# Attention pipeline of both layers: value products one turn later, with new tables for projection steps and query and activation turns

A Trainium2 kernel in raw Bass, reviewed for correctness before it was run.

## The reference

~~~python
import jax, jax.numpy as jnp
from jax import lax
import numpy as np
D_MODEL = 1024
BATCH = 1
SEQ = 512
DEPTH = 2
N_MIXERS = 2
HEAD_DIM = 64
N_Q_HEADS = D_MODEL // HEAD_DIM
N_KV_HEADS = N_Q_HEADS // 4
GROUP = N_Q_HEADS // N_KV_HEADS
ROT_DIM = HEAD_DIM // 4
ROPE_THETA = 500000.0
WINDOW = 128
BLOCK = 128
IDX_HEADS = 8
IDX_DIM = 64
IDX_ROT_DIM = IDX_DIM // 4
TOPK_MAX = 256
D_FF = 4 * D_MODEL
EPS = 1e-6
N_A = (DEPTH + 1) // 2
N_B = DEPTH // 2
QD = N_Q_HEADS * HEAD_DIM
KVD = N_KV_HEADS * HEAD_DIM
A_IN = QD + 2 * KVD
B_SPLITS = [QD, QD + KVD, QD + 2 * KVD, QD + 2 * KVD + IDX_HEADS * IDX_DIM,
            QD + 2 * KVD + IDX_HEADS * IDX_DIM + IDX_DIM]
B_IN = B_SPLITS[-1] + IDX_HEADS
kernel_name = "hybrid_swa_sink_dsa_trunk"
def rmsnorm(x, g):
    xf = x.astype(jnp.float32)
    y = xf * lax.rsqrt(jnp.mean(xf * xf, axis=-1, keepdims=True) + EPS)
    return (y * g.astype(jnp.float32)).astype(x.dtype)
def partial_rope(x, pos, rot_dim):
    inv = ROPE_THETA ** (-jnp.arange(0, rot_dim, 2, dtype=jnp.float32) / rot_dim)
    ang = pos.astype(jnp.float32)[..., None] * inv
    cos = jnp.cos(ang)[:, :, None, :]
    sin = jnp.sin(ang)[:, :, None, :]
    half = rot_dim // 2
    x1 = x[..., :half].astype(jnp.float32)
    x2 = x[..., half:rot_dim].astype(jnp.float32)
    rot = jnp.concatenate([x1 * cos - x2 * sin, x2 * cos + x1 * sin], axis=-1)
    return jnp.concatenate([rot.astype(x.dtype), x[..., rot_dim:]], axis=-1)
def sliding_window_sink_attention(h, pos, w_in, w_out, sinks):
    B, S, _ = h.shape
    nb = S // BLOCK
    proj = h @ w_in
    q, k, v = jnp.split(proj, [QD, QD + KVD], axis=-1)
    q = partial_rope(q.reshape(B, S, N_Q_HEADS, HEAD_DIM), pos, ROT_DIM)
    k = partial_rope(k.reshape(B, S, N_KV_HEADS, HEAD_DIM), pos, ROT_DIM)
    qb = q.reshape(B, nb, BLOCK, N_KV_HEADS, GROUP, HEAD_DIM)
    kb = k.reshape(B, nb, BLOCK, N_KV_HEADS, HEAD_DIM)
    vb = v.reshape(B, nb, BLOCK, N_KV_HEADS, HEAD_DIM)
    def with_prev(t):
        prev = jnp.concatenate([jnp.zeros_like(t[:, :1]), t[:, :-1]], axis=1)
        return jnp.concatenate([prev, t], axis=2)
    kk, vv = with_prev(kb), with_prev(vb)
    scores = jnp.einsum('bnqhgd,bnkhd->bnhgqk', qb, kk).astype(jnp.float32) * (HEAD_DIM ** -0.5)
    r = jnp.arange(BLOCK)[:, None] + BLOCK
    c = jnp.arange(2 * BLOCK)[None, :]
    diff = r - c
    within = (diff >= 0) & (diff < WINDOW)
    blk = jnp.arange(nb)[:, None, None]
    valid = within[None] & ((blk > 0) | (c[None] >= BLOCK))
    scores = jnp.where(valid[None, :, None, None], scores, -jnp.inf)
    sink = sinks.astype(jnp.float32).reshape(1, 1, N_KV_HEADS, GROUP, 1, 1)
    m = jnp.maximum(jnp.max(scores, axis=-1, keepdims=True), sink)
    p = jnp.exp(scores - m)
    probs = p / (jnp.sum(p, axis=-1, keepdims=True) + jnp.exp(sink - m))
    out = jnp.einsum('bnhgqk,bnkhd->bnqhgd', probs.astype(vv.dtype), vv)
    return out.reshape(B, S, QD) @ w_out
def dsa_sparse_attention(h, pos, w_in, w_out):
    B, S, _ = h.shape
    nb = S // BLOCK
    n_sel = min(TOPK_MAX, S // 4)
    proj = h @ w_in
    q, k, v, qi, ki, wi = jnp.split(proj, B_SPLITS, axis=-1)
    q = partial_rope(q.reshape(B, S, N_Q_HEADS, HEAD_DIM), pos, ROT_DIM)
    k = partial_rope(k.reshape(B, S, N_KV_HEADS, HEAD_DIM), pos, ROT_DIM)
    v = v.reshape(B, S, N_KV_HEADS, HEAD_DIM)
    qi = partial_rope(qi.reshape(B, S, IDX_HEADS, IDX_DIM), pos, IDX_ROT_DIM)
    ki = partial_rope(ki.reshape(B, S, 1, IDX_DIM), pos, IDX_ROT_DIM)[:, :, 0]
    wi = wi * ((IDX_HEADS ** -0.5) * (IDX_DIM ** -0.5))
    qb = jnp.moveaxis(q.reshape(B, nb, BLOCK, N_KV_HEADS, GROUP, HEAD_DIM), 1, 0)
    qib = jnp.moveaxis(qi.reshape(B, nb, BLOCK, IDX_HEADS, IDX_DIM), 1, 0)
    wib = jnp.moveaxis(wi.reshape(B, nb, BLOCK, IDX_HEADS), 1, 0)
    key_pos = jnp.arange(S)
    def block(args):
        q_blk, qi_blk, wi_blk, i = args
        t = i * BLOCK + jnp.arange(BLOCK)
        logits = jnp.einsum('bthd,bsd->bths', qi_blk, ki).astype(jnp.float32)
        score = jnp.einsum('bths,bth->bts', jax.nn.relu(logits), wi_blk.astype(jnp.float32))
        score = jnp.where(key_pos[None, None, :] <= t[None, :, None], score, -jnp.inf)
        _, idx = lax.top_k(score, n_sel)
        sel_ok = idx <= t[None, :, None]
        k_sel = jax.vmap(lambda kb_, ib_: kb_[ib_])(k, idx)
        v_sel = jax.vmap(lambda vb_, ib_: vb_[ib_])(v, idx)
        s = jnp.einsum('bthgd,btkhd->bhgtk', q_blk, k_sel).astype(jnp.float32) * (HEAD_DIM ** -0.5)
        s = jnp.where(sel_ok[:, None, None], s, -jnp.inf)
        pr = jax.nn.softmax(s, axis=-1)
        return jnp.einsum('bhgtk,btkhd->bthgd', pr.astype(v_sel.dtype), v_sel)
    outs = lax.map(block, (qb, qib, wib, jnp.arange(nb)))
    out = jnp.moveaxis(outs, 0, 1).reshape(B, S, QD)
    return out @ w_out
def squared_relu_mlp(h, w_up, w_down):
    a = jax.nn.relu(h @ w_up)
    return (a * a) @ w_down
def setup_inputs(seed: int = 0) -> dict:
    key = jax.random.key(seed)
    ks = jax.random.split(key, 10)
    f32 = jnp.float32
    x = jax.random.normal(ks[0], (BATCH, SEQ, D_MODEL), f32)
    positions = jnp.broadcast_to(jnp.arange(SEQ, dtype=jnp.int32)[None, :], (BATCH, SEQ))
    norm_gains = 1.0 + 0.05 * jax.random.normal(ks[1], (DEPTH, 4, D_MODEL), f32)
    w_mlp_up = jax.random.normal(ks[2], (DEPTH, D_MODEL, D_FF), f32) * D_MODEL ** -0.5
    w_mlp_down = jax.random.normal(ks[3], (DEPTH, D_FF, D_MODEL), f32) * D_FF ** -0.5
    a_w_in = jax.random.normal(ks[4], (N_A, D_MODEL, A_IN), f32) * D_MODEL ** -0.5
    a_w_out = jax.random.normal(ks[5], (N_A, QD, D_MODEL), f32) * QD ** -0.5
    a_sinks = 0.5 * jax.random.normal(ks[6], (N_A, N_Q_HEADS), f32)
    b_w_in = jax.random.normal(ks[7], (N_B, D_MODEL, B_IN), f32) * D_MODEL ** -0.5
    b_w_out = jax.random.normal(ks[8], (N_B, QD, D_MODEL), f32) * QD ** -0.5
    return {"x": x, "positions": positions, "norm_gains": norm_gains,
            "w_mlp_up": w_mlp_up, "w_mlp_down": w_mlp_down,
            "a_w_in": a_w_in, "a_w_out": a_w_out, "a_sinks": a_sinks,
            "b_w_in": b_w_in, "b_w_out": b_w_out}
def reference(x, positions, norm_gains, w_mlp_up, w_mlp_down, a_w_in, a_w_out, a_sinks, b_w_in, b_w_out):
    ia = 0
    ib = 0
    for layer in range(DEPTH):
        g = norm_gains[layer]
        hn = rmsnorm(x, g[0])
        if layer % N_MIXERS == 0:
            mix = sliding_window_sink_attention(hn, positions, a_w_in[ia], a_w_out[ia], a_sinks[ia])
            ia += 1
        else:
            mix = dsa_sparse_attention(hn, positions, b_w_in[ib], b_w_out[ib])
            ib += 1
        x = x + rmsnorm(mix, g[1])
        hn = rmsnorm(x, g[2])
        x = x + rmsnorm(squared_relu_mlp(hn, w_mlp_up[layer], w_mlp_down[layer]), g[3])
    return x
_drawn_inputs = setup_inputs
def setup_inputs(seed=0):
    import zlib
    import numpy as np
    out = dict(_drawn_inputs(seed))
    spreads = {}
    factors = {'a_sinks': 2.935}
    for name, (base, spread) in spreads.items():
        noise = np.random.default_rng([zlib.crc32(name.encode()), seed]).standard_normal(out[name].shape)
        drawn = base * np.exp(spread * noise) if base else spread * noise
        out[name] = __import__('jax').numpy.asarray(drawn.astype(out[name].dtype))
    for name, factor in factors.items():
        out[name] = (out[name] * factor).astype(out[name].dtype)
    return out
~~~

## The kernel before

This version passed the check below.

Parts that the change does not touch are left out, as marked.

~~~python
import concourse.bass as bass
from concourse import mybir
from contextlib import ExitStack
P = 128
D, SEQ, DEPTH = 1024, 512, 2
NH, NKV, HD = 16, 4, 64
GROUP = NH // NKV
FF = 4 * D
IDX_HEADS, IDX_DIM = 8, 64
TOPK = min(256, SEQ // 4)
EPS = 1e-6
KT = D // P
NB = SEQ // P
QD, KVD = NH * HD, NKV * HD
SCALE = HD ** -0.5
IDX_SCALE = IDX_HEADS ** -0.5 * IDX_DIM ** -0.5
ROT, HALF_ROT = HD // 4, HD // 8
NEG = -1.0e30
TAKEN = -3.0e38
UNIT = 4 * 512
QUARTERS = 4
HID = FF // QUARTERS // P
UPS, PARTS, LAST = 4, 7, QUARTERS - 1
LAYER_TILES = 8 * QUARTERS + 8
KI_COLS = IDX_DIM + IDX_HEADS
PI = 3.141592653589793
TWO_PI_PARTS = (6.25, 0.033203125, 2 * PI - 6.25 - 0.033203125)
ROUND = 12582912.0
PI_IN = 3.1415925
TRIG_OPS = 11
HALF = SEQ // 2
HALVES = (slice(0, HALF), slice(HALF, SEQ))
EVERY = slice(0, SEQ)
U = {"in0": 0, "out0": 6, "mlp0": 10, "qi": 51, "ki": 53, "in1": 54, "out1": 60, "mlp1": 64}
FIRSTS = {"in0": 0, "out0": 3, "mlp0": 5, "qi": 15, "ki": 16, "in1": 16, "out1": 19, "mlp1": 21}
PRODUCTS = (("A11", "B11"), ("S1", "T1"), ("S2", "T2"), ("S4", "B22"), ("A12", "B21"), ("S3", "T3"), ("A22", "T4"))
A_PLACE = (0, 1, 2, 3, 0, 1, 2)
S_ORDER = (("S1", 0), ("S2", 0), ("S1", 1), ("S2", 1), ("S4", 0), ("S4", 1))
T_ORDERED = ("T1", "T2", "T4")
PHASE = (("part", 0), ("up", 0), ("part", 1), ("up", 1), ("part", 2), ("up", 2), ("part", 3), ("part", 4), ("up", 3), ("part", 5),
         ("part", 6))
def up_unit(layer, q, n):
    u0 = U[f"mlp{layer}"]
    return u0 + n if q == 0 else u0 + UPS + len(PHASE) * (q - 1) + PHASE.index(("up", n))
def part_unit(layer, q, i):
    return U[f"mlp{layer}"] + UPS + len(PHASE) * q + PHASE.index(("part", i))
def down_unit(layer, n):
    return U[f"mlp{layer}"] + UPS + len(PHASE) * LAST + n
def mlp_role(layer, u):
    n = u - U[f"mlp{layer}"]
    if n < UPS:
        return "up", 0, n
    q, n = divmod(n - UPS, len(PHASE))
    if q == LAST:
        return "down", LAST, n
    what, n = PHASE[n]
    return what, q + (what == "up"), n
B_PLACE = {"B12": 0, "T1": 1, "B21": 0, "T4": 0, "B11": 1, "T2": 1, "B22": 2, "T3": 3}
DOWN_PLACE = (2, 1, 3, 0)
def raw_loads():
    order = [(u, u % 2) for u in range(2, U["mlp0"])]
    for layer in range(DEPTH):
        order += [(up_unit(layer, 0, n), n % 2) for n in range(UPS)]
        order += [((layer, 0, "B22"), 2), (up_unit(layer, 1, 0), 4), ((layer, 0, "B12"), 0), ((layer, 0, "B11"), 1)]
        for q in range(LAST):
            n = q + 1
            order += [(up_unit(layer, n, 1), 4), ((layer, q, "B21"), 0), (up_unit(layer, n, 2), 4), (up_unit(layer, n, 3), 4)]
            if n < LAST:
                order += [((layer, n, "B22"), 2), ((layer, n, "B11"), 1), (up_unit(layer, n + 1, 0), 4), ((layer, n, "B12"), 0)]
            else:
                order += [(down_unit(layer, m), DOWN_PLACE[m]) for m in range(4)]
        if not layer:
            order += [(U["qi"], 1), (U["qi"] + 1, 0), (U["ki"], 1)]
            order += [(u, u % 2) for u in range(U["in1"], U["mlp1"])]
    count, loads = [0] * 5, {}
    for key, place in order:
        count[place] += 1
        loads[key] = (place, count[place])
    return loads
RAW = raw_loads()
PAIRS = (((0, 0), (0, 1), (0, 2), (1, 0), (1, 1), (1, 2), (0, 3), (1, 3)),
         ((0, 0), (1, 0), (0, 1), (1, 1), (0, 2), (1, 2), (0, 3), (1, 3)))
TURNS = 16
PT_PLACES = 8
PROB_PLACES = 3
def turn(layer, n):
    p, i = PAIRS[layer][n // 2]
    return p, i, n % 2
def key_blocks(layer, i):
    return list(range(i + 1)) if layer else list(range(max(0, i - 1), i + 1))
PT_AT = [0]
for _l in range(DEPTH):
    for _n in range(TURNS):
        PT_AT.append(PT_AT[-1] + len(key_blocks(_l, turn(_l, _n)[1])))
def pt_of(layer, n):
    return range(PT_AT[16 * layer + n], PT_AT[16 * layer + n + 1])
FILL_IN = (12, 20)
FILL = ({-1: (0, 1), 0: (2, 3), 1: (4,), 2: (5,), 3: (6,), 4: (7,), 5: (8,), 6: (9,), 7: (10,), 8: (11,),
         9: (12,), 10: (13, 14), 11: (15, 16), 12: (17, 18), 13: (19,), 14: (20,), 15: (21,)},
        {0: (0,), 1: (1,), 3: (2,), 4: (3,), 5: (4,), 6: (5,), 7: (6,), 8: (7,), 10: (8,), 11: (9,), 12: (10,), 13: (11,),
         14: (12,), 15: (13,)})
Q_TURN = ({-1: ((1, 0), (1, 1)), 1: ((1, 2),), 2: ((1, 3),), 4: ((2, 0),), 5: ((2, 1),), 8: ((2, 2),), 9: ((2, 3),)},
          {-1: ((2, 0),), 0: ((2, 1),), 4: ((2, 2),), 5: ((2, 3),)})
H_TURN = ({13: (0,), 15: (1,)}, {10: (0,), 15: (1,)})
SPLITS = ({-1: (4,), 1: (5,), 6: (6,), 8: (7,), 9: (8,), 10: (9,)}, {1: (60,), 4: (61,), 5: (62,), 6: (63,)})
NEXT_SLOT = (5, 6, 7)
COPIES_FIRST = (7,)
POOL_UNITS = (60, 61, 62, 63)
FILL_OUT = (12, 4)
def in_step(layer, s):
    return s // 8, (s % 4) // 2, 2 * ((s % 8) // 4) + s % 2
def q_no(layer, c, j):
    return 4 * (c - 1) + j if not layer else 7 + 4 * c + j
def d_no(layer, what, a, j):
    if not layer:
        return 4 * a + j if what == "in" else 12 + 2 * j + a
    if what == "ki":
        return 22
    if what == "qi":
        return 19 + j + (j >= 3)
    return 24 + 4 * a + j if what == "in" else 36 + 2 * j + a
def t_order(layer):
    if not layer:
        order = [("h", 0, 0, 0), ("h", 0, 0, 1), ("h", 0, 1, 0), ("h", 0, 1, 1),
                 ("h", 0, 2, 0), ("h", 0, 2, 1), ("h", 0, 3, 0), ("h", 0, 3, 1),
                 ("k", 0), ("k", 1), ("k", 2), ("k", 3)]
    else:
        order = [("h", 2, j, h) for j in range(NB) for h in range(2)]
        order += [("q", 8), ("q", 9), ("ki_tok",), ("ki_back",), ("q", 10), ("k", 4), ("k", 5), ("k", 6)]
        order += [("k", 7), ("q", 11), ("q", 12), ("q", 13), ("q", 14)]
    for n in range(-1, 17):
        pts = [("pt", K) for K in pt_of(layer, n - 1)] if 0 <= n - 1 < TURNS else []
        order += pts[:2]
        order += [("q", q_no(layer, c, j)) for c, j in Q_TURN[layer].get(n, ())]
        order += [("h", 2 * layer + 1, j, h) for j in H_TURN[layer].get(n, ()) for h in range(2)]
        order += pts[2:]
    turned = [j for js in H_TURN[layer].values() for j in js]
    order += [("h", 2 * layer + 1, j, h) for j in range(NB) if j not in turned for h in range(2)]
    return order
T_ORDER = (t_order(0), t_order(1))
def t_bank(layer, use):
    return 2 + 4 * layer + T_ORDER[layer].index(use) % 2
# ... lines 143 to 158 left out
def hybrid_trunk(nc, x, positions, gains, w_up, w_down, a_in, a_out, sinks, b_in, b_out, consts, out):
    f32, f32r, i32 = mybir.dt.float32, mybir.dt.float32r, mybir.dt.int32
    ALU, ACT = mybir.AluOpType, mybir.ActivationFunctionType
    ctx = ExitStack()
    with ctx:
# ... lines 164 to 174 left out
        def sem(name):
            return ctx.enter_context(nc.semaphore(name))
        X = sb("X", [NB, D])
# ... lines 178 to 210 left out
        G = sb("G", [D])
# ... lines 212 to 225 left out
        banks = [ctx.enter_context(nc.psum_tensor(f"bank{i}", [P, 512], f32)) for i in range(8)]
# ... lines 227 to 402 left out
        def halves(w):
            return (t.rearrange("p (k n) -> p k n", k=4) for t in w)
        def width(layer, i):
            return len(key_blocks(layer, i)) * P
        NORMS = {1: (0, 1), 2: (0, 3), 3: (1, 1), 4: (1, 3)}
        def pair_of(layer, p, i):
# ... lines 409 to 537 left out
        def _(pool):
# ... lines 539 to 541 left out
            pool.wait_ge(setup_g, 3)
            nc.gpsimd.affine_select(out=band[:, 0:P], in_=band[:, 0:P], compare_op=ALU.is_gt, fill=NEG, base=0,
                                    pattern=[[1, P]], channel_multiplier=-1).then_inc(setup_g, 1)
            nc.gpsimd.affine_select(out=band[:, P:2 * P], in_=band[:, P:2 * P], compare_op=ALU.is_ge, fill=NEG, base=0,
                                    pattern=[[-1, P]], channel_multiplier=1).then_inc(setup_g, 1)
            n_rope, ropes, roped = [0], {}, []
# ... lines 548 to 581 left out
            def normed(layer, n):
                N = 16 * layer + n
                W = width(layer, turn(layer, n)[1])
# ... lines 585 to 609 left out
            def put_sinks(n):
                p, i, rh = turn(0, n)
                W = width(0, i)
                if n >= 3:
# ... lines 614 to 625 left out
            for layer in range(DEPTH):
# ... lines 627 to 652 left out
                for n in range(-1, 17):
                    if not layer and n + 1 < TURNS:
                        put_sinks(n + 1)
                    if 0 <= n < TURNS:
                        normed(layer, n)
                    for j in pending:
                        rstd_y(norm, j)
                    pending = []
                    for u in SPLITS[layer].get(n - 1, ()):
                        if u in POOL_UNITS:
                            split_low(u)
                    for s in FILL[layer].get(n, ()):
                        if s < FILL_OUT[layer]:
                            c, h, j = in_step(layer, FILL_IN[layer] + s)
# ... lines 667 to 682 left out
        def _(act):
# ... lines 684 to 692 left out
            def split(u):
# ... lines 694 to 700 left out
                elif u != 2:
                    act.wait_ge(*w_spent(w_before(u)))
                if name[:3] == "out" or name[:3] == "mlp" and mlp_role(layer, u)[0] == "down":
                    last = nc.scalar.activation(w_h, whole, ACT.Copy)
                elif name == "ki":
# ... lines 706 to 768 left out
                                         ACT.Copy, scale=rs_x[:, j:j + 1]).then_inc(q_out, 1)
            def k_high(layer, j):
                act.wait_ge(k_t, 4 * layer + j + 1)
                nc.scalar.activation(k_hi[:, :, blk(j)], banks[t_bank(layer, ("k", 4 * layer + j))][:, 0:256].rearrange(
                    "p (a n) -> p a n", a=2), ACT.Copy).then_inc(k_hi_done, 1)
            def q_high(layer, qn):
                act.wait_ge(q_t, qn + 1)
                nc.scalar.activation(q_place(q_reg(layer)[0], layer, qn), banks[t_bank(layer, ("q", qn))][:].rearrange(
                    "p (r n) -> p r n", r=4), ACT.Copy).then_inc(q_hi_done, 1)
            def relued(X_):
                W = (X_ // 8 + 2) * P
                act.wait_ge(idx_ready, X_ + 1)
                if X_ >= 2:
                    act.wait_ge(idx_acc, X_ - 1)
                nc.scalar.activation(relu[:, X_ % 2, 0:W], banks[idx_bank(X_)][:, 0:W], ACT.Relu).then_inc(idx_relu, 1)
            def expo(layer, n, c):
                N = 16 * layer + n
                W = width(layer, turn(layer, n)[1])
                act.wait_ge(s_masked, 4 * N + (0, 2, 1, 3)[c] + 1)
                if not layer:
                    act.wait_ge(sink_put, N + 1)
                    W += 1
                v = probs[:, N % 3, c, 0:W]
                nc.scalar.activation(v, v, ACT.Exp, bias=neg_max[:, N % 3, c:c + 1], scale=-1.0,
                                     accum_out=row_sum[:, N % 3, c:c + 1]).then_inc(exp_done, 1)
            def pt_copy(layer, K):
                act.wait_ge(pt_ready, K + 1)
                if K >= PT_PLACES:
                    act.wait_ge(pv_done, K - PT_PLACES + 1)
                nc.scalar.activation(pt[:, K % PT_PLACES, :], banks[t_bank(layer, ("pt", K))][:], ACT.Copy).then_inc(pt_out, 1)
            def o_high(layer, pair):
                p, i = PAIRS[layer][pair]
                act.wait_ge(pv_done, PT_AT[16 * layer + 2 * pair + 2])
                nc.scalar.activation(q_reg(layer)[0][:, 4 * p:4 * p + 4, blk(i)], banks[o_bank(layer, pair)][:].rearrange(
                    "p (r n) -> p r n", r=4), ACT.Copy).then_inc(o_hi_done, 1)
            def attention(layer):
                norm = 2 * layer + 1
                for n in range(-1, 17):
                    if n >= 3 and n % 2:
                        o_high(layer, (n - 2) // 2)
                    Ks = list(pt_of(layer, n - 1)) if 0 <= n - 1 < TURNS else []
                    if n == -1:
                        for c, j in Q_TURN[layer][n]:
                            q_high(layer, q_no(layer, c, j))
                        for u in SPLITS[layer].get(n, ()):
                            split(u)
                    if n == 0 and not layer:
                        q_scaled(0, 1, 2)
                    for K in Ks[:2]:
                        pt_copy(layer, K)
                    for u in SPLITS[layer].get(n - 1, ()) if n > 0 else ():
                        if u in COPIES_FIRST:
                            split(u)
                    for c, j in Q_TURN[layer].get(n, ()) if n >= 0 else ():
                        q_high(layer, q_no(layer, c, j))
                    for j in H_TURN[layer].get(n, ()):
                        high(norm, j)
                    if n + 1 < TURNS:
                        expo(layer, n + 1, 0)
                        expo(layer, n + 1, 2)
                    for K in Ks[2:]:
                        pt_copy(layer, K)
                    if n + 1 < TURNS:
                        expo(layer, n + 1, 1)
                        expo(layer, n + 1, 3)
                    for s in FILL[layer].get(n, ()):
                        if s < FILL_OUT[layer]:
                            c, h, j = in_step(layer, FILL_IN[layer] + s)
                            if h and (layer, n, j) != (0, 0, 2):
                                q_scaled(layer, c, j)
                        else:
                            j, c, h = (s - FILL_OUT[layer]) // 4, (s - FILL_OUT[layer]) % 4 // 2, s % 2
                            if h:
                                y_square(norm, j, c)
                    for u in SPLITS[layer].get(n, ()) if n >= 0 else ():
                        if u not in COPIES_FIRST:
                            split(u)
                o_high(layer, 7)
                y_square(norm, 2, 1)
            def relu_tile(layer, q, t):
                act.wait_ge(tile_done, tile_no(layer, q, t) + 1)
                if t >= 2 or q:
                    act.wait_ge(tile_out, tile_no(layer, q, t - 2) + 1)
                nc.scalar.activation(tmp[:, t % 2, :], banks[hid_bank(layer, q, t)][:], ACT.Relu).then_inc(relu_done, 1)
            def a_high(layer, q, i, a):
                name, m = PRODUCTS[i][0], A_PLACE[i]
                if name[0] == "S":
                    act.wait_ge(*s_of(layer, q, name, a))
                else:
                    act.wait_ge(tile_out, tile_no(layer, q, a if i == 0 and q == 0 else 2 * a + 1 if i == 0 else 7) + 1)
                if i >= 4:
                    act.wait_ge(*part_used(layer, q, i - 4, a))
                elif q:
                    act.wait_ge(*part_used(layer, q - 1, (4, 5, 6, 3)[i], 1))
                nc.scalar.activation(hid[layer][m][0][:, 2 * a:2 * a + 2, :], a_of(name, a), ACT.Copy).then_inc(a_hi_done, 1)
            def b_high(layer, q, i, a):
                name = PRODUCTS[i][1]
                u = part_unit(layer, q, i)
                if name[0] == "T":
                    act.wait_ge(*t_of(layer, q, name, a))
                else:
                    act.wait_ge(*loaded((layer, q, name)))
                act.wait_ge(*row_free(u, 2 * a + 1))
                nc.scalar.activation(half_of(w_hi[:, u % 2, :], a), b_of(name, a), ACT.Copy).then_inc(b_hi_done, 1)
# ... lines 873 to 1066 left out
        def _(dve):
# ... lines 1068 to 1073 left out
            def split(u):
# ... lines 1075 to 1078 left out
                dve.wait_ge(w_hi_done, hi_no(u))
                if name[:3] == "out" or name[:3] == "mlp" and mlp_role(layer, u)[0] == "down":
                    last = nc.vector.tensor_tensor(w_l, whole, w_h.bitcast(f32), ALU.subtract)
                elif name == "ki":
# ... lines 1083 to 1139 left out
                    dve.wait_ge(yg_done, 4 * norm - 4 + (j + 1 if (norm, j) != (4, 3) else 0))
                    if (norm, j) == (4, 3):
                        dve.wait_ge(yg_last_done, 1)
                    parts = (y_of(j, 0), yg[:, j % 2, :])
                for c, v in enumerate(parts):
                    xv = X[:, j, 512 * c:512 * c + 512]
                    nc.vector.scalar_tensor_tensor(out=xv, in0=v, scalar=rs_y[:, j:j + 1], in1=xv, op0=ALU.mult,
                                                   op1=ALU.add).then_inc(x_new, 1)
            def masked(layer, n, es):
                N = 16 * layer + n
                p, i, rh = turn(layer, n)
                W = width(layer, i)
                mask = own if i == 0 else score[:, i - 1, 0:W] if layer else band[:]
                if es[0] == 0 and (n >= 3 or layer):
                    dve.wait_ge(pt_ready, PT_AT[N - 2])
                for e in es:
                    rr, a = e // 2, e % 2
                    c = 2 * a + rr
                    h = 8 * p + 4 * a + 2 * rh + rr
                    dve.wait_ge(s_ready, 4 * N + (4 if W <= 256 else e + 1))
                    src = banks[s_bank(layer, a)][:, 256 * rr:256 * rr + W] if W <= 256 else banks[s_bank(layer, a)][:, 0:W]
                    nc.vector.tensor_tensor_reduce(out=probs[:, N % 3, c, 0:W], in0=src, in1=mask, scale=-SCALE,
                                                   scalar=ceiling if layer else neg_sink[:, h:h + 1],
                                                   op0=ALU.add, op1=ALU.min, accum_out=neg_max[:, N % 3, c:c + 1]).then_inc(s_masked, 1)
            def inverse(layer, n):
                N = 16 * layer + n
                dve.wait_ge(exp_done, 4 * N + 4)
                nc.vector.reciprocal(inv_sum[:, N % 3, :], row_sum[:, N % 3, :]).then_inc(inv_done, 1)
            def o_low(layer, pair):
                p, i = PAIRS[layer][pair]
                hi, lo = (t[:, 4 * p:4 * p + 4, blk(i)] for t in q_reg(layer))
                dve.wait_ge(o_hi_done, 8 * layer + pair + 1)
                nc.vector.tensor_tensor(lo, banks[o_bank(layer, pair)][:].rearrange("p (r n) -> p r n", r=4),
                                        hi.bitcast(f32), ALU.subtract).then_inc(o_lo_done, 1)
            def attention(layer, others):
                norm = 2 * layer + 1
                pending = []
                for n in range(-1, 17):
                    if n >= 3 and n % 2:
                        o_low(layer, (n - 2) // 2)
                    if n == -1:
                        for c, j in Q_TURN[layer][n]:
                            q_low(layer, q_no(layer, c, j))
                    for j in pending:
                        mean_square(norm, j)
                    first = (0, 1, 2, 3) if n + 1 < TURNS and width(layer, turn(layer, n + 1)[1]) <= 256 else (0, 1)
                    if n + 1 < TURNS:
                        masked(layer, n + 1, first)
                    for c, j in Q_TURN[layer].get(n, ()) if n >= 0 else ():
                        q_low(layer, q_no(layer, c, j))
                    for j in H_TURN[layer].get(n, ()):
                        low(norm, j)
                    if n + 1 < TURNS and len(first) == 2:
                        others(n, 0)
                        masked(layer, n + 1, (2, 3))
                        others(n, 1)
                    for u in SPLITS[layer].get(n - 1, ()) if n > 0 else ():
                        if u in NEXT_SLOT:
                            split(u)
                    for j in pending:
                        x_update(norm, j)
                    pending = []
                    for s in FILL[layer].get(n, ()):
                        if s >= FILL_OUT[layer]:
                            j, c, h = (s - FILL_OUT[layer]) // 4, (s - FILL_OUT[layer]) % 4 // 2, s % 2
                            if h:
                                out_gained(layer, j, c)
                            if h and c:
                                pending.append(j)
                    if n == -1 and not layer:
                        split(4)
                    if n + 1 < TURNS:
                        inverse(layer, n + 1)
                    for u in SPLITS[layer].get(n, ()) if n >= 0 else ():
                        if u not in POOL_UNITS and u not in NEXT_SLOT:
                            split(u)
                    others(n, 2)
                o_low(layer, 7)
                out_gained(layer, 2, 1)
                mean_square(norm, 2)
                split(U[f"mlp{layer}"])
                x_update(norm, 2)
                out_gained(layer, 3, 0)
                split(U[f"mlp{layer}"] + 1)
                out_gained(layer, 3, 1)
                mean_square(norm, 3)
                low(norm, 2)
                x_update(norm, 3)
                low(norm, 3)
            top_n = [0]
            def top_wait():
                dve.wait_ge(top_v, top_n[0])
            rounds = {b: 0 for b in range(1, NB)}
            def top_round(bs):
                for b in bs:
                    rounds[b] += 1
                    nc.vector.max(top8[:, b - 1, :], score[:, b - 1, 0:(b + 1) * P]).then_inc(top_v, 1)
                top_n[0] += len(bs)
                top_wait()
                for b in bs:
                    v = score[:, b - 1, 0:(b + 1) * P]
                    nc.vector.match_replace(v, top8[:, b - 1, :], v, TAKEN).then_inc(top_v, 1)
                top_n[0] += len(bs)
                top_wait()
            def top_rounds(b, n):
                while rounds[b] < n:
                    top_round([b])
            def top_mask(b):
                v = score[:, b - 1, 0:(b + 1) * P]
                nc.vector.tensor_scalar(v, v, TAKEN / 2, NEG, ALU.is_gt, ALU.mult).then_inc(top_v, 1)
                top_n[0] += 1
                top_wait()
            def accumulate(X_):
                b, h = X_ // 8 + 1, X_ % 8
                W = (b + 1) * P
# ... lines 1255 to 1512 left out
            for c in TWO_PI_PARTS:
                link(nc.vector.scalar_tensor_tensor(out=ang[:], in0=turns[:], scalar=-c, in1=ang[:], op0=ALU.mult, op1=ALU.add))
            link(nc.vector.tensor_scalar(ang[:], ang[:], PI_IN, -PI_IN, ALU.min, ALU.max))
            assert n[0] == TRIG_OPS
            dve.wait_ge(sink_in, 16)
# ... lines 1518 to 1587 left out
            def more_rounds(n, part):
                if part < 2:
                    if n + 1 < len(ROUNDS_3):
                        top_rounds(3, min(rounds[3] + 1, ROUNDS_3[n + 1]))
                    return
                if n + 1 < len(ROUNDS_2):
                    top_rounds(2, ROUNDS_2[n + 1])
                    if n + 2 == len(ROUNDS_2):
                        top_mask(2)
                if n + 1 < len(ROUNDS_3):
                    top_rounds(3, ROUNDS_3[n + 1])
                    if n + 2 == len(ROUNDS_3):
                        top_mask(3)
            attention(1, more_rounds)
# ... lines 1602 to 1605 left out
        def _(pe):
            t_use = [[], []]
            def t_free(layer, use):
                order = T_ORDER[layer]
                t_use[layer].append(use)
                n = len(t_use[layer]) - 1
                assert order[n] == use, (layer, n, order[n], use)
                if n >= 2:
# ... lines 1614 to 1654 left out
            def dense(u, h, layer, d, xs_, j, ks=(0, 1, 2, 3)):
                hi, lo = halves(w_place(u))
                bank = banks[d_bank(layer, d)] if h or ks[0] else d_free(layer, d)
                for k in ks:
                    xh, xl = xs_[0][:, 4 * h + k, blk(j)], xs_[1][:, 4 * h + k, blk(j)]
# ... lines 1660 to 1770 left out
            def index(first):
                b = first // 8 + 1
                W = (b + 1) * P
# ... lines 1774 to 1789 left out
            def scores(layer, n, rr):
                N = 16 * layer + n
                p, i, rh = turn(layer, n)
                W, k0 = width(layer, i), key_blocks(layer, i)[0] * P
                if rr == 0:
                    pe.wait_ge(k_lo_done, 4 * layer + i + 1)
                    pe.wait_ge(q_lo_done, q_no(layer, p + 1, i) + 1)
                    if N:
                        pe.wait_ge(s_masked, 4 * N)
                elif W > 256:
                    pe.wait_ge(s_masked, 4 * N + 2)
                qh, ql = q_reg(layer)
                c0 = 256 * rr if W <= 256 else 0
                pairs = []
                for a in range(2):
                    rows = slice(64 * a, 64 * a + 64)
                    t = 4 * p + 2 * rh + rr
                    pairs.append((banks[s_bank(layer, a)][:, c0:c0 + W], qh[rows, t, blk(i)], ql[rows, t, blk(i)],
                                  k_hi[rows, p, k0:k0 + W], k_lo[rows, p, k0:k0 + W]))
                for ins in by_rows(pairs):
                    ins.then_inc(s_ready, 1)
            def transposes(layer, n, c):
                N = 16 * layer + n
                K = PT_AT[N] + c
                bank = t_free(layer, ("pt", K))
                if c == 0:
                    pe.wait_ge(p_done, 4 * N + 4)
                for e in range(4):
                    ins = nc.tensor.transpose(bank[:, blk(e)], probs[:, N % 3, e, blk(c)], ident[:, 0:P])
                ins.then_inc(pt_ready, 1)
            def weighted(layer, n, c):
                N = 16 * layer + n
                p, i, rh = turn(layer, n)
                kbs = key_blocks(layer, i)
                K = PT_AT[N] + c
                pe.wait_ge(pt_out, K + 1)
                if c == 0 and rh == 0 and n >= 4:
                    pe.wait_ge(o_lo_done, 8 * layer + n // 2 - 1)
                bank = banks[o_bank(layer, n // 2)]
                for a in range(2):
                    g = 2 * p + a
                    ins = nc.tensor.matmul(bank[64 * a:64 * a + 64, 256 * rh:256 * rh + 256],
                                           kvs[:, kbs[c], KVD + HD * g:KVD + HD * g + HD], pt[:, K % PT_PLACES, 256 * a:256 * a + 256],
                                           start=c == 0, stop=c == len(kbs) - 1)
                ins.then_inc(pv_done, 1)
            CUTS = {1: ((0, 1, 2, 3),), 2: ((0, 1, 2, 3),), 3: ((0, 1), (2, 3)), 4: ((0, 1), (2,), (3,))}
            def attention(layer):
                norm = 2 * layer + 1
                def fill(s, ks=(0, 1, 2, 3)):
                    if s < FILL_OUT[layer]:
                        in_work(layer, FILL_IN[layer] + s, ks)
                    else:
                        m = s - FILL_OUT[layer]
                        out_work(layer, m // 4, m % 4 // 2, m % 2, ks)
                def turned(n):
                    for c, j in Q_TURN[layer].get(n, ()):
                        queries_turned(layer, q_no(layer, c, j))
                    for j in H_TURN[layer].get(n, ()):
                        new_x(norm, j)
                def scores_of(n):
                    scores(layer, n, 0)
                    if width(layer, turn(layer, n)[1]) <= 256:
                        scores(layer, n, 1)
                for n in (-1, 0):
                    steps = FILL[layer].get(n, ())
                    for s in steps[:1]:
                        fill(s)
                    if n == -1:
                        turned(n)
                        for s in steps[1:]:
                            fill(s)
                    scores_of(n + 1)
                    if n == 0:
                        turned(n)
                        for s in steps[1:]:
                            fill(s)
                for n in range(1, 17):
                    Ks = len(pt_of(layer, n - 1))
                    for c in range(min(Ks, 2)):
                        transposes(layer, n - 1, c)
                    if n + 1 < TURNS:
                        scores_of(n + 1)
                    turned(n)
                    steps = FILL[layer].get(n, ())
                    cut = CUTS[Ks]
                    for s in steps[:-1]:
                        fill(s)
                    if steps:
                        fill(steps[-1], cut[0])
                    for c in range(Ks):
                        weighted(layer, n - 1, c)
                        if c == 0 and n + 1 < TURNS and width(layer, turn(layer, n + 1)[1]) > 256:
                            scores(layer, n + 1, 1)
                        if c + 2 < Ks:
                            transposes(layer, n - 1, c + 2)
                        if steps and c + 1 < len(cut):
                            fill(steps[-1], cut[c + 1])
            def out_tail(layer):
                for j, c in ((2, 1), (3, 0), (3, 1)):
                    for h in range(2):
                        out_work(layer, j, c, h)
                new_x(2 * layer + 1, 2)
            def mlp(layer):
                u0 = U[f"mlp{layer}"]
                norm = 2 * layer + 1
                xs_ = q_reg(layer)
                def up_half(h, half):
                    u = u0 + h
                    hi, lo = halves(w_place(u))
                    cols = HALVES[half]
                    if half == 0:
                        pe.wait_ge(*low_of(u))
                    pe.wait_ge(h_lo, h_no(norm, 2 * half + 1, h) + 1)
                    for n, (k, m) in enumerate((k, m) for k in range(4) for m in range(4)):
                        t = 2 * half + m // 2
                        ins = three(banks[hid_bank(layer, 0, t)][:, HALVES[m % 2]], hi[:, k, blk(m)], lo[:, k, blk(m)],
                                    xs_[0][:, 4 * h + k, cols], xs_[1][:, 4 * h + k, cols],
                                    h == 0 and k == 0 and m % 2 == 0, h == 1 and k == 3 and m % 2 == 1)
                        if not half and h and n == 3:
                            new_x(norm, 3)
                        if half and h == 0 and n == 15:
                            ins.then_inc(first_half_done, 1)
                        if h == 1 and k == 3 and m % 2 == 1:
                            ins.then_inc(tile_done, 1)
                def up(q, n):
                    g, h = n // 2, n % 2
                    u = up_unit(layer, q, n)
                    hi, lo = (t[:, u % 2, :].rearrange("p (k n) -> p k n", k=4) for t in (w_hi, w_lo))
                    if q == 0:
                        pe.wait_ge(*low_of(u))
                    order = [(k, m) for k in range(4) for m in range(4)] if q else [(k, m) for m in range(4) for k in range(4)]
                    for k, m in order:
                        t = 4 * g + m
                        if q and m == 0:
                            pe.wait_ge(up_lo_done, 4 * up_no(layer, q, n) + k + 1)
# ... lines 1925 to 2075 left out
            mlp(1)
            assert [len(u) for u in t_use] == [len(o) for o in T_ORDER]
def constants():
    import numpy as np
# ... lines 2080 to 2083 left out
def kernel(x, positions, norm_gains, w_mlp_up, w_mlp_down, a_w_in, a_w_out, a_sinks, b_w_in, b_w_out):
# ... lines 2085 to 2095 left out
    ):
        a = np.ascontiguousarray(a).reshape(shape)
        arrays[f"in_{name}"] = a
        args.append(nc.dram_tensor(f"in_{name}", a.shape, mybir.dt.from_np(a.dtype), kind="ExternalInput").ap())
    out = nc.dram_tensor("out", (SEQ, D), mybir.dt.float32, kind="ExternalOutput").ap()
# ... lines 2101 to 2104 left out
~~~

## The change

The change takes the latency of copying transposed probabilities out of PSUM off the TensorEngine's path. Slot n now transposes turn n-1 and multiplies turn n-2 by the values, so the copies have a whole slot to land. The output evacuation (`o_high`, `o_low`) moves to the end of its slot. The filler projection steps are spread again: layer 0's last query group runs both contraction halves of one row block before starting the next, and the turns that depend on them shift to match.

~~~diff
--- before.py
+++ after.py
@@ -94,15 +94,15 @@
         PT_AT.append(PT_AT[-1] + len(key_blocks(_l, turn(_l, _n)[1])))
 def pt_of(layer, n):
     return range(PT_AT[16 * layer + n], PT_AT[16 * layer + n + 1])
 FILL_IN = (12, 20)
-FILL = ({-1: (0, 1), 0: (2, 3), 1: (4,), 2: (5,), 3: (6,), 4: (7,), 5: (8,), 6: (9,), 7: (10,), 8: (11,),
-         9: (12,), 10: (13, 14), 11: (15, 16), 12: (17, 18), 13: (19,), 14: (20,), 15: (21,)},
-        {0: (0,), 1: (1,), 3: (2,), 4: (3,), 5: (4,), 6: (5,), 7: (6,), 8: (7,), 10: (8,), 11: (9,), 12: (10,), 13: (11,),
+FILL = ({-1: (0, 1), 0: (2,), 1: (3,), 2: (4,), 3: (6,), 4: (5,), 5: (7,), 6: (8,), 7: (10,), 8: (9,), 9: (11,),
+         10: (12, 13), 11: (14, 15), 12: (16, 17), 13: (18, 19), 14: (20,), 15: (21,)},
+        {0: (0,), 1: (1,), 3: (2,), 4: (3,), 6: (4,), 7: (5,), 8: (6,), 9: (7,), 10: (8,), 11: (9,), 12: (10,), 13: (11,),
          14: (12,), 15: (13,)})
-Q_TURN = ({-1: ((1, 0), (1, 1)), 1: ((1, 2),), 2: ((1, 3),), 4: ((2, 0),), 5: ((2, 1),), 8: ((2, 2),), 9: ((2, 3),)},
+Q_TURN = ({-1: ((1, 0), (1, 1)), 1: ((1, 2),), 2: ((1, 3),), 4: ((2, 0),), 6: ((2, 1),), 8: ((2, 2),), 10: ((2, 3),)},
           {-1: ((2, 0),), 0: ((2, 1),), 4: ((2, 2),), 5: ((2, 3),)})
-H_TURN = ({13: (0,), 15: (1,)}, {10: (0,), 15: (1,)})
+H_TURN = ({13: (0,), 15: (1,)}, {11: (0,), 15: (1,)})
 SPLITS = ({-1: (4,), 1: (5,), 6: (6,), 8: (7,), 9: (8,), 10: (9,)}, {1: (60,), 4: (61,), 5: (62,), 6: (63,)})
 NEXT_SLOT = (5, 6, 7)
 COPIES_FIRST = (7,)
 POOL_UNITS = (60, 61, 62, 63)
@@ -803,10 +803,8 @@
                     "p (r n) -> p r n", r=4), ACT.Copy).then_inc(o_hi_done, 1)
             def attention(layer):
                 norm = 2 * layer + 1
                 for n in range(-1, 17):
-                    if n >= 3 and n % 2:
-                        o_high(layer, (n - 2) // 2)
                     Ks = list(pt_of(layer, n - 1)) if 0 <= n - 1 < TURNS else []
                     if n == -1:
                         for c, j in Q_TURN[layer][n]:
                             q_high(layer, q_no(layer, c, j))
@@ -830,8 +828,10 @@
                         pt_copy(layer, K)
                     if n + 1 < TURNS:
                         expo(layer, n + 1, 1)
                         expo(layer, n + 1, 3)
+                    if n >= 3 and n % 2:
+                        o_high(layer, (n - 3) // 2)
                     for s in FILL[layer].get(n, ()):
                         if s < FILL_OUT[layer]:
                             c, h, j = in_step(layer, FILL_IN[layer] + s)
                             if h and (layer, n, j) != (0, 0, 2):
@@ -1174,10 +1174,8 @@
             def attention(layer, others):
                 norm = 2 * layer + 1
                 pending = []
                 for n in range(-1, 17):
-                    if n >= 3 and n % 2:
-                        o_low(layer, (n - 2) // 2)
                     if n == -1:
                         for c, j in Q_TURN[layer][n]:
                             q_low(layer, q_no(layer, c, j))
                     for j in pending:
@@ -1209,8 +1207,10 @@
                     if n == -1 and not layer:
                         split(4)
                     if n + 1 < TURNS:
                         inverse(layer, n + 1)
+                    if n >= 3 and n % 2:
+                        o_low(layer, (n - 3) // 2)
                     for u in SPLITS[layer].get(n, ()) if n >= 0 else ():
                         if u not in POOL_UNITS and u not in NEXT_SLOT:
                             split(u)
                     others(n, 2)
@@ -1831,9 +1831,8 @@
                     ins = nc.tensor.matmul(bank[64 * a:64 * a + 64, 256 * rh:256 * rh + 256],
                                            kvs[:, kbs[c], KVD + HD * g:KVD + HD * g + HD], pt[:, K % PT_PLACES, 256 * a:256 * a + 256],
                                            start=c == 0, stop=c == len(kbs) - 1)
                 ins.then_inc(pv_done, 1)
-            CUTS = {1: ((0, 1, 2, 3),), 2: ((0, 1, 2, 3),), 3: ((0, 1), (2, 3)), 4: ((0, 1), (2,), (3,))}
             def attention(layer):
                 norm = 2 * layer + 1
                 def fill(s, ks=(0, 1, 2, 3)):
                     if s < FILL_OUT[layer]:
@@ -1862,29 +1861,34 @@
                     if n == 0:
                         turned(n)
                         for s in steps[1:]:
                             fill(s)
-                for n in range(1, 17):
-                    Ks = len(pt_of(layer, n - 1))
-                    for c in range(min(Ks, 2)):
+                for n in range(1, TURNS + 2):
+                    turning = len(pt_of(layer, n - 1)) if n - 1 < TURNS else 0
+                    summing = len(pt_of(layer, n - 2)) if n >= 2 else 0
+                    wide = n + 1 < TURNS and width(layer, turn(layer, n + 1)[1]) > 256
+                    second = wide or turning > 2 or summing > 2
+                    for c in range(min(turning, 2)):
                         transposes(layer, n - 1, c)
                     if n + 1 < TURNS:
                         scores_of(n + 1)
+                    for c in range(min(summing, 2)):
+                        weighted(layer, n - 2, c)
                     turned(n)
                     steps = FILL[layer].get(n, ())
-                    cut = CUTS[Ks]
                     for s in steps[:-1]:
                         fill(s)
                     if steps:
-                        fill(steps[-1], cut[0])
-                    for c in range(Ks):
-                        weighted(layer, n - 1, c)
-                        if c == 0 and n + 1 < TURNS and width(layer, turn(layer, n + 1)[1]) > 256:
+                        fill(steps[-1], (0, 1) if second else (0, 1, 2, 3))
+                    if second:
+                        for c in range(2, turning):
+                            transposes(layer, n - 1, c)
+                        if wide:
                             scores(layer, n + 1, 1)
-                        if c + 2 < Ks:
-                            transposes(layer, n - 1, c + 2)
-                        if steps and c + 1 < len(cut):
-                            fill(steps[-1], cut[c + 1])
+                        for c in range(2, summing):
+                            weighted(layer, n - 2, c)
+                        if steps:
+                            fill(steps[-1], (2, 3))
             def out_tail(layer):
                 for j, c in ((2, 1), (3, 0), (3, 1)):
                     for h in range(2):
                         out_work(layer, j, c, h)
~~~

## The check

The check is the build for the chip, then a run in the instruction-level simulator with its race detector on. The run must end, and the outputs must be finite and agree with the reference within bounds. The ways it can end:

A. it passes
B. a data race: two accesses to the same memory (SBUF, PSUM or DRAM) that nothing orders, a PSUM bank conflict among them
C. a semaphore race: a wait that different increments can meet, or an increment or clear that is not ordered with a wait and can change what the wait sees
D. deadlock or hang: instructions wait on each other for ever, whether the build finds the cycle, the simulator stops, or the run times out
E. NaN or inf turns up in an output or on the way
F. wrong values: finite, but they differ from the reference by more than the check allows
G. a read of memory that was never written or still holds another tile's data, or an access out of bounds
H. the build refuses the kernel: no space, an operand or instruction that the hardware rules do not allow, or a check of the builder such as low-precision accumulation
I. the chip stops the program with an error

## The review, before the run

**Transposes against `T_ORDER`.** `t_order` is built from `Q_TURN` and `H_TURN`, so it follows the new tables. PE still issues two transposes, then `turned(n)`, then transposes 2 and up. The order assert and the final length assert hold. Slot 17 adds only `weighted(layer, 15, c)`. Safe.

**`pt` places.** Two turns are now live, at most 4 + 4 blocks, and `PT_PLACES = 8`. For c=3 of turn n-1, `pt_copy` waits until turn n-3 is consumed. PE does that in slot n-1, before the transposes of slot n. Safe.

**Output banks.** `weighted` for turn 4 sits in slot 6 and needs `o_lo_done` of pair 0, which DVE gives in slot 3. `(n - 3) // 2` gives pairs 0 to 6 at n = 3..15, the same set as before, and pair 7 stays after the loop. `start=c == 0` groups stay sequential on the same partitions of a bank. Safe.

**Split fills.** `(0, 1)` then `(2, 3)` covers each k once, and `d_free` is called only when `ks[0]` is 0. With `second` set, PE issues transposes 2 and up before `scores(..., 1)`. They need `pt_copy`, `high` and `low`, which ACT and DVE do before anything that needs the second score half. Safe.

**Queries, layer 0.** `q_scaled` now runs at slots 3, 5, 7, 9 and the turns are at 4, 6, 8, 10. `scores(8)` in PE slot 7 needs query 5, lowered in DVE slot 6. `scores(14)` in slot 13 needs query 7, lowered in slot 10. Safe.

**Residual updates.** Layer 1's s=7 is at slot 9, `x_update` at 10 and the turn at 11. Layer 0's s=15 and s=19 stay at slots 11 and 13. Output steps find their pairs lowered: layer 0 s=17 needs pair 4 (DVE slot 11) and runs in slot 12. Safe.

**Weight places: least trust.** Fill s maps to `in_step(0, 12 + s)`. That makes s=4, 5, 8, 9 the h=0 half of c=2 (unit 4) and s=6, 7, 10, 11 the h=1 half (unit 5).

`SPLITS` is unchanged and splits unit 6 at slot 6. `split` on ACT does `act.wait_ge(*w_spent(w_before(u)))`. The helper is not shown, but the old tables suggest `w_before(6)` is 4:
- Units 4, 6, 7, 60 and 61 were listed in `SPLITS` under exactly the slots (-1, 6, 8, 1, 4) where units 2, 4, 5, 58 and 59 were last used.
- Units 8 and 62 come one slot after the last input step.
- The MLP addresses its weights as `w_hi[:, u % 2, :]`.

Unit 4's last use is s=9 (j=3). The old table had it in slot 6 (`6: (9,)`). The new one has `6: (8,), 7: (10,), 8: (9,)`, so it is now in slot 8.

Tracing from there:
1. ACT finishes the copies of turn 5 and `expo(7)` in slot 6, then stops at the end of that slot in `split(6)`, waiting for unit 4 to be spent.
2. PE runs slot 7 and enters slot 8. `transposes(7)` and `scores(9)` can go, since DVE completes `masked(8)` before its own `split(6)`.
3. PE then reaches `weighted(layer, 6, 0)`, which waits on `pt_out` for turn 6. That copy belongs to ACT slot 7.
4. `fill(9)` comes after that wait in slot 8, so unit 4 is never spent.
5. DVE is also stuck in slot 7, in `split(6)` at `dve.wait_ge(w_hi_done, hi_no(u))`.

ACT waits for PE's s=9, and PE waits for ACT's turn-6 copy: a closed cycle. Unit 7 escapes it. Its ACT split is early in slot 9 and unit 5's last use, s=11, is in PE slot 9, with nothing from later in ACT between. The escape for unit 6 would be a hidden place map in which it does not follow unit 4.

**Numerics and memory.** The same products are accumulated per bank, and no new operand or shape appears. NaN, bounds and build refusals look unlikely.

A 17%, B 4%, C 2%, D 71%, E 1%, F 3%, G 1%, H 1%, I 0%

Forecast: D.

## The result

The version deadlocked.

~~~text
DeadlockException: Deadlock detected!
simulate(): machine quiescent with 9 timeline(s) still parked — deadlock:
  core 0 I-1236: parked on SemWait { wait: SyncWait { sync_type: semaphore, id: 116, ant_name: Some("first_half_done"), wait_mode: sem_ge_imm, wait_value: Some(3), wait_reg: None }, receive_overhead_ns: 8 }
  core 0 I-1238: parked on DeviceAcquire { device: Engine { engine: Activation, component: WAIT_STAGE }, role: OTHER, parts: DeviceParts { mask: 65535, mode: 0 } }
  core 0 I-164: parked on SemWait { wait: SyncWait { sync_type: semaphore, id: 115, ant_name: Some("w_lo_done"), wait_mode: sem_ge_imm, wait_value: Some(5), wait_reg: None }, receive_overhead_ns: 0 }
  core 0 I-3360: parked on SemWait { wait: SyncWait { sync_type: semaphore, id: 114, ant_name: Some("w_hi_done"), wait_mode: sem_ge_imm, wait_value: Some(5), wait_reg: None }, receive_overhead_ns: 7 }
  core 0 I-3362: parked on DeviceAcquire { device: Engine { engine: DVE, component: WAIT_STAGE }, role: OTHER, parts: DeviceParts { mask: 65535, mode: 0 } }
  core 0 I-3364: parked on DeviceAcquire { device: Engine { engine: DVE, component: WAIT_STAGE }, role: OTHER, parts: DeviceParts { mask: 65535, mode: 0 } }
  core 0 I-3366: parked on DeviceAcquire { device: Engine { engine: DVE, component: WAIT_STAGE }, role: OTHER, parts: DeviceParts { mask: 65535, mode: 0 } }
  core 0 I-590: parked on SemWait { wait: SyncWait { sync_type: semaphore, id: 142, ant_name: Some("q_out"), wait_mode: sem_ge_imm, wait_value: Some(7), wait_reg: None }, receive_overhead_ns: 8 }
  core 0 I-6332: parked on SemWait { wait: SyncWait { sync_type: semaphore, id: 173, ant_name: Some("pt_out"), wait_mode: sem_ge_imm, wait_value: Some(11), wait_reg: None }, receive_overhead_ns: 12 }
  Core 0: PE waits for ACT, ACT waits for PE.
  Core 0: PE is stuck at I-6332 (EventSemaphore, just before kernel.py:1831): pt_out (Sem173) is 10 and must be >= 11. ACT I-1239 (Activation, kernel.py:798) would add 1, but comes 2 instructions after I-1236, where ACT is stuck; 57 more instructions would add to it.
  Core 0: ACT is stuck at I-1236 (Activation, kernel.py:704): first_half_done (Sem116) is 2 and must be >= 3. PE I-6353 (Matmult, kernel.py:1662) would add 1, but comes 19 instructions after I-6332, where PE is stuck; 28 more instructions would add to it.
  Core 0: DVE is stuck at I-3360 (TensorTensor, kernel.py:1081): w_hi_done (Sem114) is 4 and must be >= 5. ACT I-1236 (Activation, kernel.py:704) would add 1, but ACT is stuck at it; 32 more instructions would add to it.
[cut]
~~~

## The repair

A later version passed the same check. Against the failing version:

~~~diff
--- before.py
+++ after.py
@@ -89,23 +89,23 @@
 def key_blocks(layer, i):
     return list(range(i + 1)) if layer else list(range(max(0, i - 1), i + 1))
 PT_AT = [0]
 for _l in range(DEPTH):
     for _n in range(TURNS):
         PT_AT.append(PT_AT[-1] + len(key_blocks(_l, turn(_l, _n)[1])))
 def pt_of(layer, n):
     return range(PT_AT[16 * layer + n], PT_AT[16 * layer + n + 1])
 FILL_IN = (12, 20)
-FILL = ({-1: (0, 1), 0: (2,), 1: (3,), 2: (4,), 3: (6,), 4: (5,), 5: (7,), 6: (8,), 7: (10,), 8: (9,), 9: (11,),
+FILL = ({-1: (0, 1), 0: (2, 3), 1: (4,), 2: (5,), 3: (6,), 4: (7,), 5: (8,), 6: (9,), 7: (10,), 8: (11,),
          10: (12, 13), 11: (14, 15), 12: (16, 17), 13: (18, 19), 14: (20,), 15: (21,)},
         {0: (0,), 1: (1,), 3: (2,), 4: (3,), 6: (4,), 7: (5,), 8: (6,), 9: (7,), 10: (8,), 11: (9,), 12: (10,), 13: (11,),
          14: (12,), 15: (13,)})
-Q_TURN = ({-1: ((1, 0), (1, 1)), 1: ((1, 2),), 2: ((1, 3),), 4: ((2, 0),), 6: ((2, 1),), 8: ((2, 2),), 10: ((2, 3),)},
+Q_TURN = ({-1: ((1, 0), (1, 1)), 1: ((1, 2),), 2: ((1, 3),), 4: ((2, 0),), 5: ((2, 1),), 8: ((2, 2),), 9: ((2, 3),)},
           {-1: ((2, 0),), 0: ((2, 1),), 4: ((2, 2),), 5: ((2, 3),)})
 H_TURN = ({13: (0,), 15: (1,)}, {11: (0,), 15: (1,)})
 SPLITS = ({-1: (4,), 1: (5,), 6: (6,), 8: (7,), 9: (8,), 10: (9,)}, {1: (60,), 4: (61,), 5: (62,), 6: (63,)})
 NEXT_SLOT = (5, 6, 7)
 COPIES_FIRST = (7,)
 POOL_UNITS = (60, 61, 62, 63)
 FILL_OUT = (12, 4)
 def in_step(layer, s):
     return s // 8, (s % 4) // 2, 2 * ((s % 8) // 4) + s % 2
~~~

## Which parts matter

Each of these was run through the same check:

- only the part of the repair at lines 98 to 98 (from `FILL = ({-1: (0, 1), 0: (2,), 1: (3,), 2: (4,), 3: (6,), 4: (5,), 5: (`) of the failing version: passed the check
- only the part of the repair at lines 102 to 102 (from `Q_TURN = ({-1: ((1, 0), (1, 1)), 1: ((1, 2),), 2: ((1, 3),), 4: ((2, 0`) of the failing version: deadlocked, as before

## Why

**The lines.** The new `FILL` for layer 0 has `6: (8,), 7: (10,), 8: (9,)`, where the old table had `6: (9,)`. `SPLITS` still splits unit 6 in slot 6. Through `in_step(0, 12 + s)`, fill steps 4, 5, 8 and 9 are the h=0 half of column group 2, which is unit 4. Step 9 is the last of them and moved from slot 6 to slot 8.

**What ACT waits for.** In `split(u)` the line `act.wait_ge(*w_spent(w_before(u)))` guards the weight place. The helper's body is left out, but the tool names the wait: `first_half_done` is 2 and must be at least 3. `FIRSTS` gives `"in0": 0` and `"out0": 3`, so the first input projection has three first halves: units 0, 2 and 4. The third increment belongs to unit 4, after its last step.

**Order on ACT.** Slot 6 copies turn 5, runs `expo` for turn 7, and ends with `split(6)`. Slot 7 then starts with the copies of turn 6. The stuck I-1236 is at line 704 in the split. I-1239, the copy at line 798, comes two instructions later.

**Order on PE.** Slot 8 issues `transposes` of turn 7, `scores_of(9)`, then `weighted(layer, 6, 0)`, and only afterwards `fill(9)`. The layer 0 block counts of turns 0 to 5 are 1, 1, 2, 2, 2 and 2, so `PT_AT[6]` is 10. The wait `pe.wait_ge(pt_out, K + 1)` therefore asks for 11, which is the number in the message. The matmul that would raise `first_half_done` comes 19 instructions after that wait.

**The cycle.** PE's wait precedes `fill(9)`, and that wait needs the turn 6 copy. The copy follows ACT's split, which needs `fill(9)`. Neither engine can move.

DVE is stuck in its own `split` at line 1081, on `w_hi_done` 5, which ACT I-1236 would supply next. The park on `q_out` also follows from ACT being stuck, because an ACT copy raises it. The printed part of the message does not name the engine of I-164, parked on `w_lo_done`, nor that of I-590, parked on `q_out`.

**The repair.** The `FILL` line alone passed; the `Q_TURN` line alone deadlocked as before. So the `Q_TURN` part of the repair is neither needed nor enough to cure this fault.

With `6: (9,)`, `weighted` in PE slot 6 waits for the copy of turn 4 before step 9 is filled. ACT makes that copy in slot 5, ahead of `split(6)`. The place is then spent without anything ACT does after the split. This cures the cycle; no wait was removed or weakened.

The shift of `weighted` to turn n-2, the moved `o_high` and `o_low`, and the removal of `CUTS` all remained in the passing version. None of them is at fault alone. Under the old order too, step 9 in slot 8 would follow `weighted` of turn 6 in slot 7, which needs the same ACT copy, so the table entry looks fatal in either order (not run).

**Not settled.** The repair changes several entries of the `FILL` line at once. By the trace, step 9 in slot 7 might still be early enough, and moving unit 6 to a later slot in `SPLITS` might also work; neither was run. Whether step 11 in slot 9 is harmless was never reached by the failing run.

## On a chip

It would hang on a chip as well: the cycle consists of the kernel's own semaphore waits and each engine's program order. The Trainium skill's page "Debugging Trainium Hangs" names an unsatisfiable set of semaphore waits as a cause of kernel hangs. No chip run is shown.

## The review in hindsight

The forecast was right, and so was the cycle. The deciding step was setting the moved table entry against the unchanged one: "Unit 4's last use is s=9 (j=3). The old table had it in slot 6", with `SPLITS` still placing unit 6 there. The review then put the two waits in code order: "`fill(9)` comes after that wait in slot 8, so unit 4 is never spent."

The tool confirms each link. PE is stuck on `pt_out` 11, the first block of turn 6. ACT is stuck in the split on the third `first_half_done`, and DVE on `w_hi_done` in its own split.

The relation between units 6 and 4 was inferred from the old tables, because the helper's body is left out, and it was marked as the one escape. `FIRSTS` gives the first input projection three first halves, so unit 4's completion is the third. The number that the wait asks for was not visible before the run; the message shows it to be 3. That supports the count, though not the place map itself.

## What to carry to other kernels

When a schedule table moves the last use of a buffer, check every other table that places the refill of that buffer, even if it is untouched. On an in-order engine a wait for a freed place also holds back everything behind it. List what the freeing engine must itself wait for before it reaches the last use, and make sure none of that comes after the refill's wait. Here one step moved from slot 6 to slot 8, with the refill left in slot 6, and that was enough to close the cycle.
